# A change to a kernel

A Trainium2 kernel in raw Bass. Each change is traced through the code before it is run; then its result is given, and at the end why.

## The inputs

From the reference program:

~~~python
D_MODEL = 1024
BATCH = 1
SEQ = 512
DEPTH = 2
DEC_BATCH = 1
DEC_SEQ = 512
PAST_LEN = 128
GRID_W = 64
HEAD_DIM = 64
EPS = 1e-6
ATTN_HEADS = 8
ATTN_KV_HEADS = 2
Q_BLOCK = 128
ROPE_THETA = 10000.0
GLA_HEADS = 4
GLA_RANK = 16
GLA_TAU = 16.0
GLA_CHUNK = 64
MLSTM_HEADS = 4
MLSTM_CHUNK = 64
ATTN_W = ATTN_HEADS * HEAD_DIM
KV_W = ATTN_KV_HEADS * HEAD_DIM
GLA_W = GLA_HEADS * HEAD_DIM
MLSTM_W = MLSTM_HEADS * HEAD_DIM
MIX_W = ATTN_W + GLA_W + MLSTM_W
D_FF = 2816
CONV_WIDTH = 3
IN_SPLITS = (ATTN_W, KV_W, KV_W,
             GLA_W, GLA_W, GLA_W, GLA_W, 2 * GLA_RANK,
             MLSTM_W, MLSTM_W, MLSTM_W, MLSTM_W, 4 * MLSTM_HEADS)
IN_DIM = sum(IN_SPLITS)
kernel_name = "hybrid_bidir_encoder_heads"
_drawn_inputs = setup_inputs
def setup_inputs(seed: int = 0) -> dict:
    key = jax.random.key(seed)
    ks = jax.random.split(key, 20)
    f32 = jnp.float32
    nrm = lambda k, shape, scale: scale * jax.random.normal(k, shape, f32)
    gain = lambda k, shape: 1.0 + 0.02 * jax.random.normal(k, shape, f32)
    f_bias = jnp.linspace(3.0, 6.0, MLSTM_HEADS, dtype=f32)
    mlstm_gate_b = jnp.concatenate([nrm(ks[9], (DEPTH, 2, MLSTM_HEADS), 0.1),
                                    f_bias + nrm(ks[10], (DEPTH, 2, MLSTM_HEADS), 0.1)], axis=1)
    return {
        'x_prompt': jax.random.normal(ks[0], (BATCH, SEQ, D_MODEL), f32),
        'x_sample': jax.random.normal(ks[1], (DEC_BATCH, DEC_SEQ, D_MODEL), f32),
        'norm_mix_g': gain(ks[2], (DEPTH, D_MODEL)),
        'w_in': nrm(ks[3], (DEPTH, D_MODEL, IN_DIM), D_MODEL ** -0.5),
        'attn_qn_g': gain(ks[4], (DEPTH, HEAD_DIM)),
        'attn_kn_g': gain(ks[5], (DEPTH, HEAD_DIM)),
        'gla_gate_w2': nrm(ks[6], (DEPTH, 2, GLA_RANK, GLA_W), GLA_RANK ** -0.5),
        'gla_gate_b': nrm(ks[7], (DEPTH, 2, GLA_W), 0.1),
        'gla_norm_g': gain(ks[8], (DEPTH, HEAD_DIM)),
        'mlstm_gate_b': mlstm_gate_b,
        'mlstm_norm_g': gain(ks[11], (DEPTH, HEAD_DIM)),
        'w_out': nrm(ks[12], (DEPTH, MIX_W, D_MODEL), MIX_W ** -0.5),
        'norm_ffn_g': gain(ks[13], (DEPTH, D_MODEL)),
        'w_up': nrm(ks[14], (DEPTH, D_MODEL, 2 * D_FF), D_MODEL ** -0.5),
        'conv_w': nrm(ks[15], (DEPTH, CONV_WIDTH, 2 * D_FF), CONV_WIDTH ** -0.5),
        'conv_b': nrm(ks[16], (DEPTH, 2 * D_FF), 0.02),
        'w_down': nrm(ks[17], (DEPTH, D_FF, D_MODEL), D_FF ** -0.5),
    }
def setup_inputs(seed=0):
    import zlib
    import numpy as np
    out = dict(_drawn_inputs(seed))
    spreads = {}
    factors = {'attn_qn_g': 8.0,
     'attn_kn_g': 8.0,
     'gla_gate_b': 2.803,
     'gla_norm_g': 5.219,
     'mlstm_norm_g': 3.19,
     'norm_ffn_g': 2.768,
     'conv_b': 2.809}
    for name, (base, spread) in spreads.items():
        noise = np.random.default_rng([zlib.crc32(name.encode()), seed]).standard_normal(out[name].shape)
        drawn = base * np.exp(spread * noise) if base else spread * noise
        out[name] = jnp.asarray(drawn.astype(out[name].dtype))
    for name, factor in factors.items():
        out[name] = (out[name] * factor).astype(out[name].dtype)
    return out
~~~

## The kernel

This version passes the check below. Parts that the changes do not touch are left out, as marked.

~~~python
from contextlib import ExitStack
import numpy as np
import concourse.bass as bass
from concourse import mybir
from concourse.alu_op_type import AluOpType as ALU
F32 = mybir.dt.float32
F32R = mybir.dt.float32r
U32 = mybir.dt.uint32
ACT = mybir.ActivationFunctionType
AX_X = mybir.AxisListType.X
P = 128
DEPTH = 2
D = 1024
SEQ = 512
NSEQ = 2
T = NSEQ * SEQ
KT = D // P
TT = T // P
SB = SEQ // P
HD = 64
# ... lines 21 to 24 left out
NQK = AH + KVH
N_ATT = NSEQ * AH * SB
GH = MH = 4
# ... lines 28 to 33 stand in the diff
AQ, AK, AV = 0, 512, 640
BQ, BK, BV, BG, BA = 768, 1024, 1280, 1536, 1792
CQ, CK, CV, CO, CG = 1824, 2080, 2336, 2592, 2848
TOK_COLS = [AQ, AQ + 256, AK, BV, BG, CV, CO]
FEAT_COLS = [CQ, CQ + 128, CK, CK + 128, BQ, BQ + 128, BK, BK + 128]
# ... lines 39 to 42 left out
RAW, SPLIT = 3, 4
# ... lines 44 to 47 left out
GROWS = 36
RROWS = 64 + GROWS
V_MIX, V_FFN, V_GLAN, V_MLN, V_GB, V_GBI, V_GBF = 0, 8, 16, 17, 18, 22, 23
NVEC = 24
def build(nc, x_in, w_units, w_ffn, vecs, w2p, qkg, convp, rope, gmask, chunkmask, lmask, sel,
          ident_in, x_out):
    ctx = ExitStack()
    with ctx:
        def fixed(name, shape, dt=F32):
            return ctx.enter_context(nc.sbuf_tensor(name, shape, dt))
        def region(size, specs):
            assert sum(int(np.prod(shape[1:])) * 4 + 31 & ~31 for _, shape, _ in specs) <= size, specs[0][0]
            with ExitStack() as phase:
                return [phase.enter_context(nc.sbuf_tensor(n, s, d)) for n, s, d in specs]
        W_BYTES = 2 * SPLIT * UNIT * 4
        H_BYTES = 2 * KT * T * 4
        Q_BYTES = 4 * (2 * 4 * T + TT * (768 + 3 * 256 + MH * (HD + 1)) + T)
        ident = fixed("ident", [P, P])
# ... lines 66 to 77 stand in the diff
            ("Dt1", [P, 2, SB, SEQ], F32), ("qh2", [P, 2, SEQ], F32R), ("ql2", [P, 2, SEQ], F32R),
            ("ks2", [P, 2, SEQ], F32R)])
        w_hold = ctx.enter_context(nc.sbuf_tensor("w_region", [P, W_BYTES // 4], F32))
        hh, hl = region(H_BYTES, [("hh", [P, KT, T], F32R), ("hl", [P, KT, T], F32R)])
        (qs, ks, prob, pT, nmx, rsum, rinvp) = region(H_BYTES, [
# ... lines 83 to 101 stand in the diff
            ("rc", [P, 2, SB], F32), ("dn", [P, 2, SB], F32), ("t12", [P, 2, SB, HD], F32),
            ("hs", [P, SB, HD], F32), ("mss", [P, 2, TT * MH], F32)])
        Rr, Cr = yf, ri
        sels = mR[0:RROWS, :, :].rearrange("p a (b c) -> p (a b) c", c=P)
        h_hold = ctx.enter_context(nc.sbuf_tensor("h_region", [P, H_BYTES // 4], F32))
        (qkM, qkG, tokA, gv, gg, vaug, co, small) = region(Q_BYTES, [
            ("qkM", [P, 4, T], F32), ("qkG", [P, 4, T], F32), ("tokA", [P, TT, 768], F32),
            ("gv", [P, TT, 256], F32), ("gg", [P, TT, 256], F32),
            ("vaug", [P, TT, MH, HD + 1], F32), ("co", [P, TT, 256], F32),
            ("small", [P, T], F32)])
# ... lines 112 to 123 left out
        ps = ctx.enter_context(nc.psum_tensor("ps", [P, 8, 512], F32))
# ... lines 125 to 136 left out
        consts_loaded, ones_set = sem("consts_loaded"), sem("ones_set")
# ... lines 138 to 155 left out
        gla_consts, z_psum, ln_ready = msem("gla_consts"), msem("z_psum"), msem("ln_ready")
        la_ready, cum_ready, dml_ready = msem("la_ready"), msem("cum_ready"), msem("dml_ready")
        gx_ready, gx_used = msem("gx_ready"), msem("gx_used")
        ktil_psum, ktok_ready, aL_ready = msem("ktil_psum"), msem("ktok_ready"), msem("aL_ready")
        kv_psum, state_ready = msem("kv_psum"), msem("state_ready")
        gat_psum, gat_ready = msem("gat_psum"), msem("gat_ready")
        go_psum, go_evac = msem("go_psum"), msem("go_evac")
        gsq_ready, gss_ready, grms_ready = msem("gsq_ready"), msem("gss_ready"), msem("grms_ready")
        gsig_ready, gla_done = msem("gsig_ready"), msem("gla_done")
        ml_consts, yf_ready, fl_ready = msem("ml_consts"), msem("yf_ready"), msem("fl_ready")
        rc_ready, ct_psum, ct_ready = msem("rc_ready"), msem("ct_psum"), msem("ct_ready")
# ... lines 167 to 169 left out
        R_hi = msem("R_hi")
# ... lines 171 to 187 left out
        def evac_target(e):
# ... lines 189 to 197 left out
            cols = slice(s * SEQ, (s + 1) * SEQ)
# ... lines 199 to 203 left out
        def evac_source(e):
            dst, n = evac_target(e)
            src = ps[:, e % 8, 0:n]
# ... lines 207 to 212 stand in the diff
            s, h = w // MH, w % MH
            return s, h, slice(s * SEQ, (s + 1) * SEQ), slice(h % 2 * HD, (h % 2 + 1) * HD),\
                slice((1 - h % 2) * HD, (2 - h % 2) * HD)
        def fwd_or_bwd_range(d, i):
# ... lines 217 to 226 stand in the diff
                sp.wait_ge(x_loaded[k], 16)
                sp.dma_start(x_out[:, k, :], x[:, k, :]).then_inc(x_stored, 16)
            with sp.Fori(0, DEPTH) as l:
                sp.dma_start(vec[:], vecs[l]).then_inc(vec_loaded, 16)
                def load_unit(n):
                    if n >= RAW:
                        sp.wait_ge(lo_ready, n - RAW + 1)
                    sp.dma_start(raw[:, n % RAW, :], w_units[l, n]).then_inc(raw_full[n % RAW], 16)
# ... lines 235 to 238 left out
                sp.wait_ge(x_stored, l * (16 * KT) + 16 * KT)
                sp.wait_ge(h_ready, NSEQ * KT)
                sp.dma_start(ropec[:], rope[0]).then_inc(att_consts, 16)
                sp.dma_start(ropes[:], rope[1]).then_inc(att_consts, 16)
                sp.dma_start(qkgain[:], qkg[l]).then_inc(att_consts, 16)
# ... lines 244 to 251 stand in the diff
                sp.dma_start(mmask[:], lmask).then_inc(ml_consts, 16)
                sp.wait_ge(ml_done, 1)
                load_unit(N_IN + RAW)
                load_unit(N_IN + RAW + 1)
                sp.dma_start(x[:], x_out).then_inc(reloaded, 16)
                for n in range(N_IN + RAW + 2, N_UNITS):
                    load_unit(n)
                sp.wait_ge(mix_psum, 2 * TT)
                sp.dma_start(convs[:], convp[l]).then_inc(conv_loaded, 16)
# ... lines 261 to 271 left out
                for s in mixers_only:
                    sp.sem_clear(s)
                with sp.Fori(1, FT) as j:
                    load_ffn(j)
                for k in range(KT):
                    sp.wait_ge(d_done, (FT - 1) * KT + k + 1)
                    sp.dma_start(x_out[:, k, :], x[:, k, :]).then_inc(x_stored, 16)
                sp.wait_ge(layer_end, 3)
                for s in per_layer:
                    sp.sem_clear(s)
                sp.sem_inc(layer_go, 1)
# ... lines 283 to 289 stand in the diff
                for s in range(NSEQ):
                    mm = pe.matmul(ps[:, base + s, :], ones[:], sq_in[:, k % 2, s * SEQ:(s + 1) * SEQ],
                                   start=(k == 0), stop=(k == KT - 1))
                mm.then_inc(used, 1)
            for k in range(KT):
                sum_squares(k, 0, sq, first_sq_ready, first_sq_used)
            pe.wait_ge(first_rms_ready, NSEQ)
            with pe.Fori(0, DEPTH) as l:
# ... lines 298 to 304 left out
                for c in range(len(TOK_COLS)):
                    pe.wait_ge(lo_ready, 2 * c + 2)
                    slot = 2 * c % SPLIT
                    for tt in range(TT):
                        e = c * TT + tt
                        bank_free(e)
                        for k in range(KT):
                            if c == 0 and tt % SB == 0:
                                pe.wait_ge(h_ready, tt // SB * KT + k + 1)
                            tok = slice(tt * P, (tt + 1) * P)
# ... lines 315 to 346 left out
                for i in range(N_ATT + 3):
# ... lines 348 to 359 left out
                    if 2 <= i < N_ATT + 2:
# ... lines 361 to 364 left out
                        for kt in range(SB):
                            tr = pe.transpose(ps[:, 6 + v % 2, kt * P:(kt + 1) * P],
                                              prob[:, v % 3, kt * P:(kt + 1) * P], ident[:])
                        tr.then_inc(pT_psum, 1)
                    if i >= 3:
# ... lines 370 to 374 left out
                        c0 = AV + h // 4 * HD
                        for kt in range(SB):
                            mm = pe.matmul(ps[:, v % 3, 0:HD], pT[:, v % 2, kt, :],
# ... lines 378 to 451 stand in the diff
                for i, src in enumerate((Cr, mm_rows)):
                    for tt in range(TT):
                        tr = pe.transpose(ps[:, i, tt * GROWS:(tt + 1) * GROWS],
                                          src[:, tt * P:(tt + 1) * P], ident[0:GROWS, 0:GROWS])
                    tr.then_inc(ct_psum, 1)
# ... lines 457 to 459 left out
                def row_terms(w):
                    s, h, tok, _, _ = head_rows(w)
# ... lines 462 to 565 left out
        def _(act):
# ... lines 567 to 580 left out
            with act.Fori(0, DEPTH) as l:
                chain = [0]
                def link(ins):
                    chain[0] += 1
                    ins.then_inc(act_chain, 1)
                    act.wait_ge(act_chain, chain[0])
# ... lines 587 to 631 left out
                for tt in range(TT + 1):
# ... lines 633 to 640 left out
                    if tt >= 1:
                        u = tt - 1
                        tok = slice(u * P, (u + 1) * P)
# ... lines 644 to 647 left out
                for i in range(N_ATT + 2):
# ... lines 649 to 655 left out
                    if v >= 0 and v % 2 == 1:
                        act.wait_ge(pT_psum, v + 1)
                        if v >= 2:
                            act.wait_ge(ao_psum, v - 1)
                        act.activation(pT[:, 1, :, :].rearrange("p k q -> p (k q)"), ps[:, 7, :], ACT.Copy)\
# ... lines 661 to 697 stand in the diff
                                   ACT.Square, scale=HD ** -0.5).then_inc(gsq_ready, 1)
                act.wait_ge(gss_ready, 2)
                act.activation(gss[:, 1, :], gss[:, 0, :], ACT.Sqrt, bias=eps[:], scale=1.0 / HD)\
                   .then_inc(grms_ready, 1)
                for hb in range(2):
# ... lines 703 to 716 stand in the diff
                        act.wait_ge(qk_psum, SB * (w - 1))
                    q, k = qkM[rows, h // 2, tok], qkM[rows, 2 + h // 2, tok]
                    act.activation(qh2[rows, w % 2, :], q, ACT.Copy).then_inc(stk_hi, 1)
                    act.activation(ks2[rows, w % 2, :], k, ACT.Copy).then_inc(stk_hi, 1)
                    act.activation(qh2[other, w % 2, :], q, ACT.Copy).then_inc(stk_hi, 1)
# ... lines 722 to 727 left out
                act.activation(EM[:], ps[:, 1, 0:TT * GROWS].rearrange("p (t r) -> p t r", t=TT), ACT.Exp,
                               scale=-1.0).then_inc(ct_ready, 1)
                act.wait_ge(ct_ready, 2)
                for w in range(N_ML):
# ... lines 732 to 737 left out
                    bias = lambda d, i: CT[:, s * SB + i, 32 * d + h:32 * d + h + 1]
# ... lines 739 to 824 left out
        @block.vector
        def _(dve):
# ... lines 827 to 832 stand in the diff
            dve.wait_ge(first_rinv_ready, NSEQ)
            with dve.Fori(0, DEPTH) as l:
                chain = [0]
                def link(ins):
                    chain[0] += 1
                    ins.then_inc(dve_chain, 1)
                    dve.wait_ge(dve_chain, chain[0])
# ... lines 840 to 844 left out
                def norm(n, gain, units):
                    for s in range(NSEQ):
# ... lines 847 to 850 left out
                        tok = slice(s * SEQ, (s + 1) * SEQ)
# ... lines 852 to 951 left out
                for i in range(N_ATT + 3):
# ... lines 953 to 966 left out
                    if i >= 3:
                        v = i - 3
                        s, h, qt = v // (AH * SB), v // SB % AH, v % SB
                        dve.wait_ge(ao_psum, v + 1)
# ... lines 971 to 1057 stand in the diff
                    dve.tensor_reduce(gss[:, 0, hb * 16:(hb + 1) * 16],
                                      gx[:, hb, :].rearrange("p (a d) -> p a d", d=HD), AX_X, ALU.add)\
                       .then_inc(gss_ready, 1)
# ... lines 1061 to 1065 left out
                dve.wait_ge(gsig_ready, 2)
                flat = "p t c -> p (t c)"
                link(dve.tensor_tensor(oacc[:].rearrange(flat), oacc[:].rearrange(flat), gg[:].rearrange(flat), ALU.mult))
# ... lines 1069 to 1097 stand in the diff
                    q, k = qkM[rows, h // 2, tok], qkM[rows, 2 + h // 2, tok]
                    qh, kh = qh2[rows, w % 2, :].bitcast(F32), ks2[rows, w % 2, :].bitcast(F32)
                    dve.wait_ge(stk_hi, 3 * (w + 1))
                    dve.tensor_tensor(ql2[rows, w % 2, :], q, qh, ALU.subtract).then_inc(stk_lo, 1)
                    dve.tensor_tensor(ql2[other, w % 2, :], q, qh, ALU.subtract).then_inc(stk_lo, 1)
                    dve.tensor_tensor(ks2[other, w % 2, :], k, kh, ALU.subtract).then_inc(stk_lo, 1)
# ... lines 1104 to 1251 left out
    small = np.zeros((DEPTH, D, P), np.float32)
# ... lines 1253 to 1256 left out
    cols = [c + o for c in TOK_COLS for o in (0, P)] + FEAT_COLS
# ... lines 1258 to 1298 left out
~~~

## The check

Each version is built for the chip and then run in the instruction-level simulator with its race detector on. The run must end, and the outputs must be finite and agree with the reference within bounds. A version can fail by a data race, a semaphore race, a deadlock, NaN or inf, wrong values, a read of memory that it has not written, or a refusal by the build. The simulator fills memory that was never written with NaN and refuses most reads of bytes that still belong to an earlier tile.

## Change 1, to the kernel above

~~~diff
--- before.py
+++ after.py
@@ -28,6 +28,8 @@
 GLA_TAU = 16.0
 DFF = 2816
 FT = DFF // P
+TILES_AFTER = (4, 5, 7, 9, 11, 13, 14, 14)
+KEYS_AT = 9
 CH = 32
 NCH = SEQ // CH
 UNIT = KT * P
@@ -66,12 +68,14 @@
         ones = fixed("ones", [P, P])
         eps = fixed("eps", [P, 1])
         vec = fixed("vec", [P, NVEC])
+        gam = fixed("gam", [P, 2, P], U32)
+        cmask = fixed("cmask", [P, SEQ])
         raw = fixed("raw", [P, RAW, UNIT])
         with ExitStack() as w_region:
             whi = w_region.enter_context(nc.sbuf_tensor("whi", [P, SPLIT, KT, P], F32R))
             wlo = w_region.enter_context(nc.sbuf_tensor("wlo", [P, SPLIT, KT, P], F32R))
-        st, oacc, ktok = region(W_BYTES, [
-            ("states", [P, NCH, NSEQ, 2, HD], F32), ("oacc", [P, TT, 256], F32), ("ktok", [P, TT, 256], F32)])
+        st, oacc, ktok0 = region(W_BYTES, [
+            ("states", [P, NCH, NSEQ, 2, HD], F32), ("oacc", [P, TT, 256], F32), ("ktok0", [P, TT, 256], F32)])
         qd, kd = region(W_BYTES, [
             ("qd", [P, 2, AH, 2, HD], F32R), ("kd", [P, 2, 2, KVH, 2, HD], F32R)])
         Dt1, qh2, ql2, ks2 = region(W_BYTES, [
@@ -83,19 +87,19 @@
             ("qs", [P, AH, T], F32R), ("ks", [P, 2, KVH, T], F32R),
             ("prob", [P, 3, SEQ], F32), ("pT", [P, 2, SB, P], F32),
             ("nmx", [P, 64], F32), ("rsum", [P, 64], F32), ("rinvp", [P, 64], F32)])
-        (G, gx, dml, qhat, khat, qtil, ktil, attT, gam, cmask, aL, w2s, gss,
+        (G, gx, dml, ktil, qhat0, khat0, qtil0, qtil1, attT, aL, w2s, gss,
          gtmp) = region(H_BYTES, [
-            ("G", [P, 2, T], F32), ("gx", [P, 2, T], F32), ("dml", [P, T], F32),
-            ("qhat", [P, 2, T], F32), ("khat", [P, 2, T], F32), ("qtil", [P, 2, T], F32),
-            ("ktil", [P, T], F32), ("attT", [P, 2, 2, 2, P], F32),
-            ("gam", [P, 2, P], U32), ("cmask", [P, SEQ], F32), ("aL", [P, 2, NSEQ * NCH], F32),
+            ("G", [P, 2, T], F32), ("gx", [P, 2, T], F32), ("dml", [P, T], F32), ("ktil", [P, T], F32),
+            ("qhat0", [P, 2, T], F32), ("khat0", [P, 2, T], F32),
+            ("qtil0", [P, 2, T], F32), ("qtil1", [P, 2, T], F32), ("attT", [P, 2, 2, 2, P], F32),
+            ("aL", [P, 2, 2, NSEQ * NCH], F32),
             ("w2s", [P, 2, 256], F32), ("gss", [P, 2, TT * GH], F32), ("gtmp", [P, 256], F32)])
         ee = ktil[:].rearrange("p (a t) -> p a t", a=2)
-        (yf, ri, fl, Fc, mm_rows, Rs, zr, selr, mmask, CT, EM, mR, Dt0, rc, dn, t12, hs,
+        (yf, ri, fl, Fc, mm_rows, Rs, selr, mmask, CT, EM, mR, Dt0, rc, dn, t12, hs,
          mss) = region(H_BYTES, [
             ("yf", [GROWS, T], F32), ("ri", [GROWS, T], F32),
             ("fl", [GROWS, T], F32), ("Fc", [GROWS, T], F32), ("mm_rows", [GROWS, T], F32),
-            ("Rs", [RROWS, T], F32R), ("zr", [GROWS, SEQ], F32),
+            ("Rs", [RROWS, T], F32R),
             ("selr", [RROWS, 2 * MH, P], F32R), ("mmask", [P, 2, P], F32),
             ("CT", [P, TT, GROWS], F32), ("EM", [P, TT, GROWS], F32),
             ("mR", [P, 2, SEQ], F32), ("Dt0", [P, 2, SB, SEQ], F32),
@@ -207,6 +211,8 @@
             if e < E_TOK and TOK_COLS[e // TT] == CV:
                 src = src.rearrange("p (h d) -> p h d", h=MH)
             return dst, src
+        qhat, khat, qtil = (qhat0, qkG[:, 0:2, :]), (khat0, qkG[:, 2:4, :]), (qtil0, qtil1)
+        ktok = (ktok0, tokA[:, :, AK:AK + 256])
         N_ML = NSEQ * MH
         Dts = (Dt0, Dt1)
         def head_rows(w):
@@ -217,10 +223,13 @@
             return (i * P, SEQ) if d == 0 else (0, (i + 1) * P)
         def step_of(d, ci):
             return ci if d == 0 else NCH - 1 - ci
+        def tile_of(d, i):
+            return (i // 2 if d == 0 else SB - 1 - i // 2) + i % 2 * SB
         block = ctx.enter_context(nc.Block())
         @block.sync
         def _(sp):
-            sp.dma_start(ident[:], ident_in).then_inc(consts_loaded, 16)
+            for dst, src in ((ident, ident_in), (gam, gmask), (cmask, chunkmask)):
+                sp.dma_start(dst[:], src).then_inc(consts_loaded, 16)
             for k in range(KT):
                 sp.dma_start(x[:, k, :], x_in[:, k, :]).then_inc(x_loaded[k], 16)
             for k in range(KT):
@@ -244,8 +253,6 @@
                 for n in range(6, N_IN + RAW):
                     load_unit(n)
                 sp.wait_ge(ao_done, N_ATT)
-                sp.dma_start(gam[:], gmask).then_inc(gla_consts, 16)
-                sp.dma_start(cmask[:], chunkmask).then_inc(gla_consts, 16)
                 sp.dma_start(w2s[:], w2p[l]).then_inc(gla_consts, 16)
                 sp.wait_ge(gla_done, 1)
                 sp.dma_start(sels[:], sel).then_inc(ml_consts, 16)
@@ -283,7 +290,7 @@
             sp.wait_ge(x_stored, 16 * KT * (DEPTH + 1))
         @block.tensor
         def _(pe):
-            pe.wait_ge(consts_loaded, 16)
+            pe.wait_ge(consts_loaded, 48)
             pe.wait_ge(ones_set, 2)
             def sum_squares(k, base, sq_in, ready, used, count=0):
                 pe.wait_ge(ready, count + k + 1)
@@ -378,74 +385,100 @@
                                            tokA[:, s * SB + kt, c0:c0 + HD], start=(kt == 0), stop=(kt == SB - 1))
                         mm.then_inc(ao_psum, 1)
                 pe.wait_ge(ao_done, N_ATT)
-                pe.wait_ge(gla_consts, 48)
+                pe.wait_ge(gla_consts, 16)
+                def gate_inputs(d):
+                    for j in range(4):
+                        if d == 1:
+                            pe.wait_ge(la_ready, j + 1)
+                        pe.matmul(ps[:, j, :], w2s[:, d, j // 2 * P:(j // 2 + 1) * P],
+                                  small[:, j % 2 * SEQ:(j % 2 + 1) * SEQ], start=True,
+                                  stop=True).then_inc(z_psum, 1)
+                def state_keys(d, ht):
+                    r = d * 2 + ht
+                    pe.wait_ge(gx_used, 4 * r + 2)
+                    for b in range(2):
+                        if 2 * r + b >= 2:
+                            pe.wait_ge(ktok_ready, 2 * r + b - 1)
+                        for i in range(4):
+                            tt = b * 4 + i
+                            tr = pe.transpose(ps[:, 4 + b, i * P:(i + 1) * P], ktil[:, tt * P:(tt + 1) * P], ident[:])
+                        tr.then_inc(ktil_psum, 1)
+                def chunk_states(d, c):
+                    ci = step_of(d, c)
+                    n = d * (NCH - 1) + c
+                    if n >= 2:
+                        pe.wait_ge(state_ready, n - 1)
+                    rows = slice(ci % 4 * CH, (ci % 4 + 1) * CH)
+                    for s in range(NSEQ):
+                        tt = s * SB + ci // 4
+                        for h in range(GH):
+                            half = slice(h % 2 * HD, (h % 2 + 1) * HD)
+                            c0 = (s * 2 + h // 2) * HD
+                            mm = pe.matmul(ps[half, 6 + n % 2, c0:c0 + HD],
+                                           ktok[d][rows, tt, h * HD:(h + 1) * HD],
+                                           gv[rows, tt, h * HD:(h + 1) * HD], start=True, stop=True)
+                    mm.then_inc(kv_psum, 1)
+                def scores(d, i):
+                    n = d * TT + i
+                    if i >= 2:
+                        pe.wait_ge(gat_ready, n - 1)
+                    tt = tile_of(d, i)
+                    tok = slice(tt * P, (tt + 1) * P)
+                    for h in range(GH):
+                        half = slice(h % 2 * HD, (h % 2 + 1) * HD)
+                        mm = pe.matmul(ps[:, i % 2 * 2 + h % 2, h // 2 * P:(h // 2 + 1) * P],
+                                       khat[d][half, h // 2, tok], qhat[d][half, h // 2, tok], start=True, stop=True)
+                    mm.then_inc(gat_psum, 1)
+                def output_tile(d, i):
+                    if i + 1 < TT:
+                        scores(d, i + 1)
+                    n = d * TT + i
+                    tt = tile_of(d, i)
+                    s = tt // SB
+                    pe.wait_ge(state_ready, d * (NCH - 1) + min(NCH - 1, 4 * (i // 2) + 3))
+                    pe.wait_ge(gat_ready, n + 1)
+                    if n >= 1:
+                        pe.wait_ge(go_evac, n)
+                    for h in range(GH):
+                        half = slice(h % 2 * HD, (h % 2 + 1) * HD)
+                        bank, cols = 4 + h % 2, slice(h // 2 * HD, (h // 2 + 1) * HD)
+                        mm = pe.matmul(ps[:, bank, cols], attT[:, i % 2, h % 2, h // 2, :],
+                                       gv[:, tt, h * HD:(h + 1) * HD],
+                                       start=True, stop=False, skip_group_check=True)
+                        for r in range(4):
+                            c = step_of(d, tt % SB * 4 + r)
+                            t0 = tt * P + r * CH
+                            mm = pe.matmul(ps[r * CH:(r + 1) * CH, bank, cols],
+                                           qtil[d][half, h // 2, t0:t0 + CH], st[half, c, s, h // 2, :],
+                                           start=False, stop=True, skip_group_check=True)
+                    mm.then_inc(go_psum, 1)
+                gate_inputs(0)
+                state_keys(0, 0)
+                state_keys(0, 1)
+                gate_inputs(1)
+                pe.wait_ge(ktok_ready, 4)
                 for d in range(2):
                     if d == 1:
                         pe.wait_ge(go_evac, TT)
-                    for j in range(4):
-                        pe.matmul(ps[:, j, :], w2s[:, d, j // 2 * P:(j // 2 + 1) * P],
-                                  small[:, j % 2 * SEQ:(j % 2 + 1) * SEQ], start=True,
-                                  stop=True).then_inc(z_psum, 1)
-                    for ht in range(2):
-                        pe.wait_ge(gx_used, (d * 2 + ht) * 4 + 4)
-                        for b in range(2):
-                            r = (d * 2 + ht) * 2 + b
-                            if r >= 2:
-                                pe.wait_ge(ktok_ready, r - 1)
-                            for i in range(4):
-                                tt = b * 4 + i
-                                tr = pe.transpose(ps[:, 4 + b, i * P:(i + 1) * P],
-                                                  ktil[:, tt * P:(tt + 1) * P], ident[:])
-                            tr.then_inc(ktil_psum, 1)
-                    pe.wait_ge(ktok_ready, d * 4 + 4)
+                        pe.wait_ge(gx_used, 16)
+                        pe.wait_ge(ktok_ready, 8)
                     for c in range(NCH - 1):
-                        ci = step_of(d, c)
-                        n = d * (NCH - 1) + c
-                        if n >= 2:
-                            pe.wait_ge(state_ready, n - 1)
-                        rows = slice(ci % 4 * CH, (ci % 4 + 1) * CH)
-                        for s in range(NSEQ):
-                            tt = s * SB + ci // 4
-                            for h in range(GH):
-                                half = slice(h % 2 * HD, (h % 2 + 1) * HD)
-                                c0 = (s * 2 + h // 2) * HD
-                                mm = pe.matmul(ps[half, 6 + n % 2, c0:c0 + HD],
-                                               ktok[rows, tt, h * HD:(h + 1) * HD],
-                                               gv[rows, tt, h * HD:(h + 1) * HD], start=True, stop=True)
-                        mm.then_inc(kv_psum, 1)
-                    def scores(tt):
-                        n = d * TT + tt
-                        if tt >= 2:
-                            pe.wait_ge(gat_ready, n - 1)
-                        tok = slice(tt * P, (tt + 1) * P)
-                        for h in range(GH):
-                            half = slice(h % 2 * HD, (h % 2 + 1) * HD)
-                            mm = pe.matmul(ps[:, tt % 2 * 4 + h % 2, h // 2 * P:(h // 2 + 1) * P], khat[half, h // 2, tok],
-                                           qhat[half, h // 2, tok], start=True, stop=True)
-                        mm.then_inc(gat_psum, 1)
-                    scores(0)
-                    pe.wait_ge(state_ready, (d + 1) * (NCH - 1))
-                    for tt in range(TT):
-                        if tt + 1 < TT:
-                            scores(tt + 1)
-                        n = d * TT + tt
-                        pe.wait_ge(gat_ready, n + 1)
-                        if tt >= 2:
-                            pe.wait_ge(go_evac, n - 1)
-                        s = tt // SB
-                        for h in range(GH):
-                            half = slice(h % 2 * HD, (h % 2 + 1) * HD)
-                            bank, cols = 2 + tt % 2 * 4 + h % 2, slice(h // 2 * HD, (h // 2 + 1) * HD)
-                            mm = pe.matmul(ps[:, bank, cols], attT[:, tt % 2, h % 2, h // 2, :],
-                                           gv[:, tt, h * HD:(h + 1) * HD],
-                                           start=True, stop=False, skip_group_check=True)
-                            for r in range(4):
-                                c = step_of(d, tt % SB * 4 + r)
-                                t0 = tt * P + r * CH
-                                mm = pe.matmul(ps[r * CH:(r + 1) * CH, bank, cols],
-                                               qtil[half, h // 2, t0:t0 + CH], st[half, c, s, h // 2, :],
-                                               start=False, stop=True, skip_group_check=True)
-                        mm.then_inc(go_psum, 1)
+                        chunk_states(d, c)
+                        if c == 3:
+                            pe.wait_ge(la_ready, 8)
+                            pe.wait_ge(gx_used, 8)
+                            scores(d, 0)
+                        for i in range(TT):
+                            if TILES_AFTER[i] == c:
+                                if d == 0 and i == 4:
+                                    pe.wait_ge(ktok_ready, 6)
+                                output_tile(d, i)
+                        if d == 0 and c == KEYS_AT:
+                            pe.wait_ge(go_evac, 4)
+                            state_keys(1, 0)
+                    if d == 0:
+                        pe.wait_ge(go_evac, TT)
+                        state_keys(1, 1)
                 pe.wait_ge(gla_done, 1)
                 pe.wait_ge(ml_consts, 32)
                 pe.wait_ge(rc_ready, 1)
@@ -661,37 +694,42 @@
                            .then_inc(pT_odd, 1)
                 act.wait_ge(ao_done, N_ATT)
                 for d in range(2):
+                    if d == 1:
+                        act.wait_ge(ktil_psum, 4)
                     for j in range(4):
                         r = d * 4 + j
                         if r >= 2:
                             act.wait_ge(la_ready, r - 1)
                         act.wait_ge(z_psum, r + 1)
                         e = ee[:, j % 2, :]
-                        link(act.activation(e, ps[:, j, :], ACT.Abs, bias=vec[:, V_GB + 2 * d + j // 2:V_GB + 2 * d + j // 2 + 1]))
+                        b0 = V_GB + 2 * d + j // 2
+                        link(act.activation(e, ps[:, j, :], ACT.Abs, bias=vec[:, b0:b0 + 1]))
                         link(act.activation(e, e, ACT.Exp, scale=-1.0))
                         act.activation(e, e, ACT.Ln, bias=ones[:, 0:1]).then_inc(ln_ready, 1)
-                    act.wait_ge(cum_ready, 2 * d + 2)
                     for ht in range(2):
                         r = d * 2 + ht
-                        for m, (src, sc) in enumerate(((dml[:], 1), (dml[:], -1), (G[:, ht, :], 1), (dml[:], 1))):
+                        act.wait_ge(cum_ready, r + 1)
+                        last = CH - 1 if d == 0 else 0
+                        act.activation(aL[:, d, ht, :], G[:, ht, :].rearrange("p (c t) -> p c t", t=CH)[:, :, last],
+                                       ACT.Exp, scale=1.0 / GLA_TAU).then_inc(aL_ready, 1)
+                        for m, (src, sc) in enumerate(((G[:, ht, :], 1), (dml[:], 1), (dml[:], 1), (dml[:], -1))):
                             n = 4 * r + m
-                            if m in (0, 1, 3):
-                                act.wait_ge(dml_ready, 2 * r + (2 if m == 3 else 1))
+                            if m >= 1:
+                                act.wait_ge(dml_ready, 2 * r + (1 if m == 1 else 2))
                             if n >= 2:
                                 act.wait_ge(gx_used, n - 1)
                             act.activation(gx[:, m % 2, :], src, ACT.Exp, scale=sc / GLA_TAU).then_inc(gx_ready, 1)
-                        last = CH - 1 if d == 0 else 0
-                        if d == 1 and ht == 0:
-                            act.wait_ge(state_ready, NCH - 1)
-                        act.activation(aL[:, ht, :], G[:, ht, :].rearrange("p (c t) -> p c t", t=CH)[:, :, last],
-                                       ACT.Exp, scale=1.0 / GLA_TAU).then_inc(aL_ready, 1)
                         for b in range(2):
                             act.wait_ge(ktil_psum, 2 * r + b + 1)
-                            if d == 1 and ht == 0 and b == 0:
-                                act.wait_ge(kv_psum, NCH - 1)
-                            act.activation(ktok[:, 4 * b:4 * b + 4, ht * P:(ht + 1) * P],
+                            act.activation(ktok[d][:, 4 * b:4 * b + 4, ht * P:(ht + 1) * P],
                                            ps[:, 4 + b, :].rearrange("p (i c) -> p i c", i=4), ACT.Copy)\
                                .then_inc(ktok_ready, 1)
+                act.wait_ge(yf_ready, 1)
+                link(act.activation(fl[:], yf[:], ACT.Abs))
+                link(act.activation(fl[:], fl[:], ACT.Exp, scale=-1.0))
+                act.activation(fl[:], fl[:], ACT.Ln, bias=ones[0:GROWS, 0:1]).then_inc(fl_ready, 1)
+                act.wait_ge(rc_ready, 1)
+                act.activation(Rs[0:GROWS, :], Rr[:], ACT.Copy).then_inc(R_hi, 1)
                 act.wait_ge(go_evac, 2 * TT)
                 for hb in range(2):
                     act.activation(gx[:, hb, :].rearrange("p (t c) -> p t c", t=4), oacc[:, 4 * hb:4 * hb + 4, :],
@@ -703,14 +741,8 @@
                     act.activation(gx[:, hb, :].rearrange("p (t c) -> p t c", t=4), gg[:, 4 * hb:4 * hb + 4, :],
                                    ACT.Sigmoid).then_inc(gsig_ready, 1)
                 act.activation(co[:], co[:], ACT.Sigmoid).then_inc(msig_ready, 1)
-                act.wait_ge(yf_ready, 1)
-                link(act.activation(fl[:], yf[:], ACT.Abs))
-                link(act.activation(fl[:], fl[:], ACT.Exp, scale=-1.0))
-                act.activation(fl[:], fl[:], ACT.Ln, bias=ones[0:GROWS, 0:1]).then_inc(fl_ready, 1)
                 act.wait_ge(ml_consts, 32)
                 act.activation(selr[:], sels, ACT.Copy).then_inc(sel_ready, 1)
-                act.wait_ge(rc_ready, 1)
-                act.activation(Rs[0:GROWS, :], Rr[:], ACT.Copy).then_inc(R_hi, 1)
                 def stack_hi(w):
                     s, h, tok, rows, other = head_rows(w)
                     if w >= 2:
@@ -827,6 +859,7 @@
             dve.memset(ones[:], 1.0).then_inc(ones_set, 1)
             dve.memset(eps[:], EPS).then_inc(ones_set, 1)
             dve.wait_ge(ones_set, 2)
+            dve.wait_ge(consts_loaded, 48)
             for s in range(NSEQ):
                 dve.wait_ge(first_rms_ready, s + 1)
                 dve.reciprocal(rinv[:, s, :], rms[:, s, :]).then_inc(first_rinv_ready, 1)
@@ -971,87 +1004,157 @@
                         dve.tensor_scalar(tokA[:, s * SB + qt, h * HD:(h + 1) * HD], ps[:, v % 3, 0:HD],
                                           rinvp[:, v:v + 1], None, ALU.mult).then_inc(ao_done, 1)
                 dve.wait_ge(ao_done, N_ATT)
-                dve.wait_ge(gla_consts, 48)
+                dve.wait_ge(gla_consts, 16)
                 link(dve.memset(attT[:], 0.0))
+                def log_decay(d, j):
+                    r = d * 4 + j
+                    rev = slice(None, None, -1) if d else slice(None)
+                    gs = G[:, j // 2, j % 2 * SEQ:(j % 2 + 1) * SEQ]
+                    b0 = V_GB + 2 * d + j // 2
+                    if r == 4:
+                        dve.wait_ge(aL_ready, 2)
+                        dve.wait_ge(gx_ready, 8)
+                    dve.wait_ge(ln_ready, r + 1)
+                    link(dve.tensor_scalar(gs, ps[:, j, :], vec[:, b0:b0 + 1], 0.0, ALU.add, ALU.min))
+                    dve.tensor_tensor(gs, gs, ee[:, j % 2, :], ALU.subtract).then_inc(la_ready, 1)
+                    dve.wait_ge(la_ready, r + 1)
+                    if j % 2:
+                        for s in range(NSEQ):
+                            gq = G[:, j // 2, s * SEQ:(s + 1) * SEQ][:, rev]
+                            ins = dve.tensor_tensor_scan(gq, cmask[:], gq, 0.0, ALU.mult, ALU.add)
+                            if s == 0:
+                                link(ins)
+                            else:
+                                ins.then_inc(cum_ready, 1)
+                                dve.wait_ge(cum_ready, 2 * d + j // 2 + 1)
+                def decay_from(d, ht, what):
+                    r = d * 2 + ht
+                    mid, last = (CH // 2 - 1, CH - 1) if d == 0 else (CH // 2, 0)
+                    gc = G[:, ht, :].rearrange("p (c t) -> p c t", t=CH)
+                    dv = dml[:].rearrange("p (c t) -> p c t", t=CH)
+                    shape = [P, NSEQ * NCH, CH]
+                    if what == 0:
+                        if r >= 1:
+                            dve.wait_ge(gx_ready, 4 * r)
+                        ins = dve.tensor_tensor(dv, gc[:, :, last:last + 1].to_broadcast(shape), gc, ALU.subtract)
+                    else:
+                        dve.wait_ge(gx_ready, 4 * r + 2)
+                        ins = dve.tensor_tensor(dv, gc, gc[:, :, mid:mid + 1].to_broadcast(shape), ALU.subtract)
+                    ins.then_inc(dml_ready, 1)
+                def scaled(d, ht, m):
+                    r = d * 2 + ht
+                    n = 4 * r + m
+                    q, k = qkG[:, ht, :], qkG[:, 2 + ht, :]
+                    dst, src = ((qtil[d][:, ht, :], q), (ktil[:], k), (qhat[d][:, ht, :], q), (khat[d][:, ht, :], k))[m]
+                    dve.wait_ge(gx_ready, n + 1)
+                    if m == 1 and r >= 1:
+                        dve.wait_ge(ktil_psum, 2 * r)
+                    dve.tensor_tensor(dst, src, gx[:, m % 2, :], ALU.mult).then_inc(gx_used, 1)
+                    dve.wait_ge(gx_used, n + 1)
+                def backward_gates(c):
+                    if c < 4:
+                        log_decay(1, c)
+                    elif c == 4:
+                        decay_from(1, 0, 0)
+                        scaled(1, 0, 0)
+                    elif c == 5:
+                        scaled(1, 0, 1)
+                        decay_from(1, 0, 1)
+                    elif c == 6:
+                        scaled(1, 0, 2)
+                    elif c == 7:
+                        scaled(1, 0, 3)
+                        decay_from(1, 1, 0)
+                    elif c == 8:
+                        scaled(1, 1, 0)
+                    elif c == KEYS_AT + 2:
+                        scaled(1, 1, 1)
+                        decay_from(1, 1, 1)
+                    elif c == KEYS_AT + 3:
+                        scaled(1, 1, 2)
+                    elif c == KEYS_AT + 4:
+                        scaled(1, 1, 3)
+                def mlstm_gates(c):
+                    if c == 0:
+                        dve.wait_ge(gx_ready, 16)
+                        dve.wait_ge(aL_ready, 4)
+                        dve.wait_ge(ktil_psum, 8)
+                        dve.tensor_scalar(yf[:], small[64:64 + GROWS, :], vec[64:64 + GROWS, V_GBF:V_GBF + 1], None,
+                                          ALU.add).then_inc(yf_ready, 1)
+                    elif c == 1:
+                        link(dve.tensor_scalar(ri[:], small[0:GROWS, :], vec[0:GROWS, V_GBI:V_GBI + 1], None, ALU.add))
+                    elif c == 2:
+                        link(dve.memset(Fc[:], 0.0))
+                    elif c == 3:
+                        link(dve.memset(mm_rows[:], 0.0))
+                        link(dve.tensor_copy(Rs[32:64, :], ident[32:64, 64:65].to_broadcast([32, T])))
+                    elif c == 4:
+                        dve.wait_ge(yf_ready, 1)
+                        dve.wait_ge(fl_ready, 1)
+                        link(dve.scalar_tensor_tensor(fl[:], yf[:], 0.0, fl[:], ALU.min, ALU.subtract))
+                    elif c < 13:
+                        d, s, running_max = (c - 5) // 4, (c - 5) // 2 % 2, (c - 5) % 2
+                        rows, tok = slice(32 * d, 32 * d + MH), slice(s * SEQ, (s + 1) * SEQ)
+                        rev = slice(None, None, -1) if d else slice(None)
+                        lf, ig = fl[rows, tok][:, rev], ri[rows, tok][:, rev]
+                        if running_max:
+                            link(dve.tensor_tensor_scan(mm_rows[rows, tok][:, rev], lf, ig, 0.0, ALU.add, ALU.max))
+                        else:
+                            link(dve.tensor_tensor_scan(Fc[rows, tok][:, rev], ones[rows, 0:1].to_broadcast([MH, SEQ]),
+                                                        lf, 0.0, ALU.mult, ALU.add))
+                    elif c == 13:
+                        link(dve.tensor_tensor(Rr[:], Fc[:], mm_rows[:], ALU.subtract))
+                    else:
+                        dve.tensor_tensor(Cr[:], ri[:], Fc[:], ALU.subtract).then_inc(rc_ready, 1)
+                def mask_scores(d, i):
+                    n = d * TT + i
+                    dve.wait_ge(gat_psum, n + 1)
+                    if i >= 2:
+                        dve.wait_ge(go_psum, n - 1)
+                    dve.copy_predicated(attT[:, i % 2, :, :, :],
+                                        gam[:, d:d + 1, :].unsqueeze(1).to_broadcast([P, 2, 2, P]),
+                                        ps[:, i % 2 * 2:i % 2 * 2 + 2, 0:2 * P].rearrange("p r (q t) -> p r q t", q=2))\
+                       .then_inc(gat_ready, 1)
+                def take_output(d, i):
+                    dve.wait_ge(go_psum, d * TT + i + 1)
+                    got = ps[:, 4:6, 0:2 * HD].rearrange("p r (q d) -> p r q d", q=2)
+                    acc = oacc[:, tile_of(d, i), :].rearrange("p (q r d) -> p r q d", q=2, r=2)
+                    if d == 0:
+                        dve.tensor_copy(acc, got).then_inc(go_evac, 1)
+                    else:
+                        dve.tensor_tensor(acc, acc, got, ALU.add).then_inc(go_evac, 1)
+                for j in range(4):
+                    log_decay(0, j)
+                for ht in range(2):
+                    decay_from(0, ht, 0)
+                    scaled(0, ht, 0)
+                    scaled(0, ht, 1)
+                    decay_from(0, ht, 1)
+                    scaled(0, ht, 2)
+                    scaled(0, ht, 3)
                 for d in range(2):
-                    rev = slice(None, None, -1) if d else slice(None)
                     if d == 1:
                         link(dve.memset(attT[:], 0.0))
-                    for j in range(4):
-                        r = d * 4 + j
-                        gs = G[:, j // 2, j % 2 * SEQ:(j % 2 + 1) * SEQ]
-                        b0 = V_GB + 2 * d + j // 2
-                        dve.wait_ge(ln_ready, r + 1)
-                        link(dve.tensor_scalar(gs, ps[:, j, :], vec[:, b0:b0 + 1], 0.0, ALU.add, ALU.min))
-                        dve.tensor_tensor(gs, gs, ee[:, j % 2, :], ALU.subtract).then_inc(la_ready, 1)
-                        dve.wait_ge(la_ready, r + 1)
-                        if j % 2:
-                            for s in range(NSEQ):
-                                gq = G[:, j // 2, s * SEQ:(s + 1) * SEQ][:, rev]
-                                ins = dve.tensor_tensor_scan(gq, cmask[:], gq, 0.0,
-                                                             ALU.mult, ALU.add)
-                                if s == 0:
-                                    link(ins)
-                                else:
-                                    ins.then_inc(cum_ready, 1)
-                                    dve.wait_ge(cum_ready, 2 * d + j // 2 + 1)
-                    mid, last = (CH // 2 - 1, CH - 1) if d == 0 else (CH // 2, 0)
-                    for ht in range(2):
-                        r = d * 2 + ht
-                        gc = G[:, ht, :].rearrange("p (c t) -> p c t", t=CH)
-                        shape = [P, NSEQ * NCH, CH]
-                        q, k = qkG[:, ht, :], qkG[:, 2 + ht, :]
-                        dv = dml[:].rearrange("p (c t) -> p c t", t=CH)
-                        dve.tensor_tensor(dv, gc, gc[:, :, mid:mid + 1].to_broadcast(shape), ALU.subtract)\
-                           .then_inc(dml_ready, 1)
-                        for m, (dst, src) in enumerate(((qhat[:, ht, :], q), (khat[:, ht, :], k),
-                                                        (qtil[:, ht, :], q), (ktil[:], k))):
-                            n = 4 * r + m
-                            dve.wait_ge(gx_ready, n + 1)
-                            if m == 3 and r >= 1:
-                                dve.wait_ge(ktil_psum, 2 * r)
-                            if m == 0 and r == 2:
-                                dve.wait_ge(go_psum, TT)
-                            dve.tensor_tensor(dst, src, gx[:, m % 2, :], ALU.mult).then_inc(gx_used, 1)
-                            dve.wait_ge(gx_used, n + 1)
-                            if m == 1:
-                                dve.tensor_tensor(dv, gc[:, :, last:last + 1].to_broadcast(shape), gc, ALU.subtract)\
-                                   .then_inc(dml_ready, 1)
                     dve.wait_ge(aL_ready, 2 * d + 2)
                     link(dve.memset(st[:, 0, :, :, :], 0.0))
                     for c in range(NCH - 1):
                         ci = step_of(d, c)
                         n = d * (NCH - 1) + c
-                        decay = aL[:].rearrange("p h (s c) -> p s h c", s=NSEQ)[:, :, :, ci:ci + 1]
+                        decay = aL[:, d, :, :].rearrange("p h (s c) -> p s h c", s=NSEQ)[:, :, :, ci:ci + 1]
                         link(dve.tensor_tensor(gtmp[:].rearrange("p (s h e) -> p s h e", s=2, h=2), st[:, c, :, :, :],
                                                decay.to_broadcast([P, NSEQ, 2, HD]), ALU.mult))
                         dve.wait_ge(kv_psum, n + 1)
                         dve.tensor_tensor(st[:, c + 1, :, :, :].rearrange("p s h e -> p (s h e)"), gtmp[:],
                                           ps[:, 6 + n % 2, 0:256], ALU.add).then_inc(state_ready, 1)
                         dve.wait_ge(state_ready, n + 1)
-                    for i in range(TT + 1):
-                        if i < TT:
-                            n = d * TT + i
-                            dve.wait_ge(gat_psum, n + 1)
-                            if i >= 2:
-                                dve.wait_ge(go_psum, n - 1)
-                            dve.copy_predicated(attT[:, i % 2, :, :, :],
-                                                gam[:, d:d + 1, :].unsqueeze(1).to_broadcast([P, 2, 2, P]),
-                                                ps[:, i % 2 * 4:i % 2 * 4 + 2, 0:2 * P].rearrange(
-                                                    "p r (q t) -> p r q t", q=2))\
-                               .then_inc(gat_ready, 1)
-                        if i >= 1:
-                            tt = i - 1
-                            n = d * TT + tt
-                            dve.wait_ge(go_psum, n + 1)
-                            b = 2 + tt % 2 * 4
-                            got = ps[:, b:b + 2, 0:2 * HD].rearrange("p r (q d) -> p r q d", q=2)
-                            acc = oacc[:, tt, :].rearrange("p (q r d) -> p r q d", q=2, r=2)
-                            if d == 0:
-                                dve.tensor_copy(acc, got).then_inc(go_evac, 1)
-                            else:
-                                dve.tensor_tensor(acc, acc, got, ALU.add)\
-                                   .then_inc(go_evac, 1)
+                        (backward_gates, mlstm_gates)[d](c)
+                        if c == 4:
+                            mask_scores(d, 0)
+                        for i in range(TT):
+                            if TILES_AFTER[i] == c:
+                                if i + 1 < TT:
+                                    mask_scores(d, i + 1)
+                                take_output(d, i)
                     dve.wait_ge(go_evac, (d + 1) * TT)
                 for hb in range(2):
                     dve.wait_ge(gsq_ready, hb + 1)
@@ -1069,29 +1172,8 @@
                 dve.tensor_tensor(gg[:].rearrange(flat), oacc[:].rearrange(flat), gx[:].rearrange("p a b -> p (a b)"),
                                   ALU.mult).then_inc(gla_done, 1)
                 dve.wait_ge(gla_done, 1)
-                dve.wait_ge(ml_consts, 32)
-                dve.tensor_scalar(yf[:], small[64:64 + GROWS, :], vec[64:64 + GROWS, V_GBF:V_GBF + 1], None, ALU.add)\
-                   .then_inc(yf_ready, 1)
-                link(dve.tensor_scalar(ri[:], small[0:GROWS, :], vec[0:GROWS, V_GBI:V_GBI + 1], None, ALU.add))
-                link(dve.memset(zr[:], 0.0))
-                link(dve.memset(Fc[:], 0.0))
-                link(dve.tensor_copy(Rs[32:64, 0:SEQ], zr[0:32, :]))
-                link(dve.tensor_copy(Rs[32:64, SEQ:T], zr[0:32, :]))
-                link(dve.memset(mm_rows[:], 0.0))
-                dve.wait_ge(yf_ready, 1)
-                dve.wait_ge(fl_ready, 1)
-                link(dve.scalar_tensor_tensor(fl[:], yf[:], 0.0, fl[:], ALU.min, ALU.subtract))
-                for d in range(2):
-                    rows = slice(32 * d, 32 * d + MH)
-                    rev = slice(None, None, -1) if d else slice(None)
-                    for s in range(NSEQ):
-                        tok = slice(s * SEQ, (s + 1) * SEQ)
-                        lf, ig = fl[rows, tok][:, rev], ri[rows, tok][:, rev]
-                        link(dve.tensor_tensor_scan(Fc[rows, tok][:, rev], lf, zr[rows, :], 0.0, ALU.add, ALU.add))
-                        link(dve.tensor_tensor_scan(mm_rows[rows, tok][:, rev], lf, ig, 0.0, ALU.add, ALU.max))
-                link(dve.tensor_tensor(Rr[:], Fc[:], mm_rows[:], ALU.subtract))
-                dve.tensor_tensor(Cr[:], ri[:], Fc[:], ALU.subtract).then_inc(rc_ready, 1)
                 dve.wait_ge(R_hi, 1)
+                dve.wait_ge(rc_ready, 1)
                 dve.tensor_tensor(Rs[64:RROWS, :], Rr[:], Rs[0:GROWS, :].bitcast(F32), ALU.subtract).then_inc(R_split, 1)
                 def stack_lo(w):
                     s, h, tok, rows, other = head_rows(w)
~~~

### Trace

1. The diff, hunk by hunk.
 - Constants `TILES_AFTER` and `KEYS_AT = 9` are added.
 - `gam` (1024 B) and `cmask` (2048 B) become fixed. `ktok` becomes `ktok0`. In the H region `qtil1` is added, `aL` is doubled, and `zr` goes.
 - `qhat`, `khat`, `qtil` and `ktok` become pairs. The second members of `qhat` and `khat` lie in `qkG`, that of `ktok` in `tokA[:, :, AK:AK + 256]`. `tile_of` is added.
 - SP: `consts_loaded` now reaches 48 and `gla_consts` 16.
 - PE: `gate_inputs`, `state_keys`, `chunk_states`, `scores` and `output_tile` are interleaved. Banks 0-3 hold gates and scores, 4-5 transposes and outputs, 6-7 states.
 - ACT: `aL` comes first, the order of `gx` changes, and the mLSTM gate activations move ahead of the GLA epilogue.
 - DVE: `backward_gates` and `mlstm_gates` run inside the chunk loop, with tiles placed by `TILES_AFTER`. The old mLSTM block goes.

2. Space. H_BYTES = 2·8·1024·4 = 65536. The GLA list is G 8192, gx 8192, dml 4096, ktil 4096, qhat0, khat0, qtil0 and qtil1 at 8192 each, attT 4096, aL 512, w2s 2048, gss 256, gtmp 1024: 65280 in all. That fits with 256 B spare, and the assertion in `region` holds. The W region is 16384 + 8192 + 8192 = 32768, exactly W_BYTES. The whole-core sum cannot be formed, because lines 112 to 123 are left out.

3. Does the early mLSTM work overwrite live GLA data? yf and ri cover G, fl and Fc cover gx, mm_rows covers dml, Rs covers ktil. `mlstm_gates(0)` waits for `gx_ready` 16, `aL_ready` 4 and `ktil_psum` 8, so every ACT and PE reader of those bytes has finished. ACT refills `gx` by Square only after its `rc_ready` wait, when fl and Fc are dead; mm_rows is outside gx. Closed by `act.wait_ge(rc_ready, 1)`.

4. Values. `ident[32:64, 64:65]` holds zeros, since column 64 meets only row 64, so Rs rows 32-63 become zero. The Fc scan is 1·state + lf, the same running sum as before. Both scan inputs start at partition 0 or 32 together. For d = 1, `scaled` writes qtil1 from q at m = 0 before qhat overwrites q in place at m = 2; k goes the same way at m = 1 and 3. Legal and correct.

5. Forward gates.
 - ACT emits gx n = 0 from G. DVE emits dml 1, uses n = 0 and n = 1, then emits dml 2 after `gx_ready` 2.
 - ACT n = 2 needs `dml_ready` 2 and `gx_used` 1.
 - PE `state_keys(0, 0)` needs `gx_used` 2 and raises `ktil_psum` to 2. ACT copies, and ht = 1 repeats.
 - At the end `gx_used` is 8, `ktil_psum` 4 and `ktok_ready` 4.
 - `gate_inputs(1)` waits for `la_ready` 1 to 4, so banks 0-3 are free.
 - This phase runs through.

6. Chunks 0 to 3, d = 0. DVE runs `log_decay(1, 0..3)`. Its first call overwrites G after `aL_ready` 2 and `gx_ready` 8, both already met. ACT passes `ktil_psum` 4, and r = 7 needs `la_ready` 6. PE at c = 3 waits for `la_ready` 8 and `gx_used` 8, then writes scores into banks 0-1, whose gate readers are finished. Closed by `pe.wait_ge(la_ready, 8)`.

7. Chunks 4 to 7.
 - DVE c = 4: `decay_from(1, 0, 0)` gives dml 5, and `scaled(1, 0, 0)` needs `gx_ready` 9. ACT n = 8 needs only `cum_ready` 3 and `gx_used` 7, so it is met. Then mask 0, mask 1 and take 0 give `go_evac` 1.
 - c = 5: `gx_ready` 10, dml 6, take 1, `go_evac` 2.
 - c = 6: `gx_ready` 11.
 - c = 7: `gx_ready` 12; `decay_from(1, 1, 0)` gives dml 7; mask 3; take 2; `go_evac` 3.
 - PE has issued tiles 0 to 2 at the matching chunks.

8. Chunk 8 on DVE. State 9 is written first (`state_ready` 9), after `kv_psum` 9 from PE. Then `elif c == 8: scaled(1, 1, 0)` has r = 3 and n = 12, so it stops at `dve.wait_ge(gx_ready, n + 1)`, which is `gx_ready` 13. Can ACT supply the thirteenth?

9. ACT order for d = 1. In the ht = 0 body the four gx activations n = 8 to 11 bring `gx_ready` to 12. The same body then runs `for b in range(2): act.wait_ge(ktil_psum, 2 * r + b + 1)` with r = 2, which asks for `ktil_psum` 5 and 6. n = 12 belongs to ht = 1 and comes after both copies. The forward phase left `ktil_psum` at 4, so ACT stands at 5.

10. Who raises `ktil_psum` to 5? Only PE's `state_keys(1, 0)`, placed under `if d == 0 and c == KEYS_AT`, so at c = 9.
 - `chunk_states(0, 9)` needs `state_ready` 8, which is met.
 - `output_tile(0, 3)` issues scores 4 after `gat_ready` 3, then needs `state_ready` 7, `gat_ready` 4 and `go_evac` 3. All were reached by DVE at c = 7, so `go_psum` reaches 4.
 - Next comes `pe.wait_ge(go_evac, 4)`, before `state_keys(1, 0)`.

11. Who raises `go_evac` to 4? `take_output(0, 3)`, which DVE runs where `TILES_AFTER[3] == 9`, in its own c = 9 trip. DVE is still inside c = 8. Could an earlier take fill the count? Tiles 0, 1 and 2 at c = 4, 5 and 7 are the only ones before it, so the value is 3. Carry-over from an earlier layer would be the other source, but this is already the first layer of the run, and every printed `go_evac` increment sits in `take_output`.

12. The cycle is therefore DVE c = 8 (`gx_ready` 13) ← ACT (`ktil_psum` 5) ← PE c = 9 (`go_evac` 4) ← DVE c = 9. Each wait sits in one engine's program stream ahead of the instruction that the next one needs. The Trainium skill's big-picture page gives each engine its own instruction stream, synchronised only through semaphores, so nothing bypasses these waits.

13. Remaining places. In the backward pass, `mlstm_gates(4)` waits for `fl_ready`, which ACT produces after `ktil_psum` 8 and `yf_ready`; no cycle arises there. DVE's dropped `ml_consts` wait is covered later by `stk_hi`, which ACT raises after its own wait for 32. `output_tile(0, 4)` waits for `ktok_ready` 6 before banks 4-5 are reused. No race is visible before chunk 8.

14. Weighing. The cycle of step 12 holds on every schedule and is met in the first layer's forward pass. The unformed space total is only a possibility. The forecast is a hang, with DVE, ACT and PE each waiting on the next.

Verdict before the run: it deadlocks (chance of passing: 3 in 100).

### Result

The version deadlocked.

~~~text
DeadlockException: Deadlock detected!
simulate(): machine quiescent with 11 timeline(s) still parked — deadlock:
  Core 0: DVE waits for ACT, ACT waits for PE, PE waits for DVE.
  The program has branches, so an instruction said to be still to come may never run.
  Core 0: DVE is stuck at I-7860 (TensorTensor, kernel.py:1052): gx_ready (Sem160) is 12 and must be >= 13. ACT I-6247 (Activation, kernel.py:721) adds 1 on each pass of its loop, and ACT is stuck in that loop at I-6320; 15 more instructions would add to it.
  Core 0: ACT is stuck at I-6320 (Activation, kernel.py:724): ktil_psum (Sem162) is 4 and must be >= 5. PE I-3508 (Matmult, kernel.py:404) adds 1 on each pass of its loop, and PE is stuck in that loop at I-3739; 7 more instructions would add to it.
  Core 0: PE is stuck at I-3739 (EventSemaphore, just before kernel.py:404): go_evac (Sem170) is 3 and must be >= 4. DVE I-7814 (TensorCopy, kernel.py:1123) adds 1 on each pass of its loop, and DVE is stuck in that loop at I-7
~~~

## Trying a fix

Steps 8 to 12 found it: DVE stands in `scaled(1, 1, 0)` at `gx_ready` 12 of 13, ACT at `ktil_psum` 4 of 5, PE at `go_evac` 3 of 4. The repair must place that call after `take_output(0, 3)` in DVE's c = 9 trip; `KEYS_AT + 1` does so.

~~~diff
--- before.py
+++ after.py
@@ -1066,5 +1066,5 @@
                         scaled(1, 0, 3)
                         decay_from(1, 1, 0)
-                    elif c == 8:
+                    elif c == KEYS_AT + 1:
                         scaled(1, 1, 0)
                     elif c == KEYS_AT + 2:
~~~

DVE now reaches `take_output(0, 3)` without `gx_ready` 13, so PE can run `state_keys(1, 0)` and ACT can reach n = 12. `gx_used` 12 suffices until then. At c = 11, 12 and 13 the calls need `gx_ready` 14, 15 and 16, each reachable in order; `state_keys(1, 1)` follows `go_evac` 8. No space or count changes. The remaining risk is a fault in the backward pass or in left-out lines, which the hang hid; the printed waits show none. Chance of passing: 88 in 100.

The patched version passed the check.

The run confirms that the hang is gone and that the backward pass ends with values within bounds in the simulator; the patched version was not run on a chip. The patch cures the fault. It gives up the place of `scaled(1, 1, 0)` in trip 8, two trips earlier. "The repair must place that call after `take_output(0, 3)`" is too strong: ACT could instead emit n = 12 before the key copies of r = 2.

## Why change 1 failed

An in-order stream cannot pass a wait whose count is raised only behind another stuck wait. The rule comes from the code's waits. Before the change, each direction's gates and keys came ahead of its chunk loop, and no output tile stood between one key transpose and the next of the same direction. The Trainium skill's page on hangs lists unsatisfiable semaphore waits as a cause, so a chip would hang too (not run).

The trace in hindsight. Steps 8 to 11 decide the case and hold, and step 12 closes the cycle. The H-region sum of step 2 also recounts. That step left the whole-core sum open because lines are left out; the simulator ran the program, so the build accepted the space. Step 13's finding of no trouble in the backward pass was not reached by the first run. The patched version went through that pass in the simulator, which does not settle it for a chip.

To carry over. When work of a later phase is interleaved into a chunk loop on several engines, list for each trip the semaphore value each engine needs and the trip in which the other engine produces it. A wait closes a cycle when the engine that would raise its count cannot get there until that same wait has passed, directly or through the waits of other engines.
